# A change to a kernel

A Trainium2 kernel in raw Bass. Each change is traced through the code before it is run; then its result is given, and at the end why.

## The inputs

From the reference program:

~~~python
D_MODEL = 1024
BATCH = 1
SEQ = 512
DEPTH = 2
N_META = 16
D_MIX = D_MODEL
D_CONV = D_MIX // 2
CONV_WIDTH = 31
N_HEADS = 8
HEAD_DIM = 64
D_ATTN = N_HEADS * HEAD_DIM
N_IDX_HEADS = 8
IDX_DIM = 64
TOPK_MAX = 256
ROPE_THETA = 10000.0
Q_BLOCK = 64
POS_BLOCK = 128
LN_EPS = 1e-5
IDX_SCALE = IDX_DIM ** -0.5
IDX_W_SCALE = N_IDX_HEADS ** -0.5
DEEPNORM_ALPHA = (2.0 * DEPTH) ** 0.25
DEEPNORM_BETA = (8.0 * DEPTH) ** -0.25
IN_SIZES = [D_CONV, D_CONV, D_CONV, D_ATTN, D_ATTN, D_ATTN, D_ATTN,
            N_IDX_HEADS * IDX_DIM, IDX_DIM, N_IDX_HEADS]
D_IN = sum(IN_SIZES)
IN_SPLITS = [sum(IN_SIZES[:i + 1]) for i in range(len(IN_SIZES) - 1)]
DEPTH_2 = 1
GRID_W = 64
N_Q_HEADS = 8
N_KV_HEADS = 2
GQA_GROUP = N_Q_HEADS // N_KV_HEADS
ATTN_WIDTH = N_Q_HEADS * HEAD_DIM
KV_WIDTH = N_KV_HEADS * HEAD_DIM
Q_BLOCK_2 = 128
AXIAL_DIM = HEAD_DIM // 2
CHUNK = 128
N_GROUPS = 8
GMLP_WIDTH = 512
GROUP_DIM = GMLP_WIDTH // N_GROUPS
N_BRANCHES = 2
EPS = 1e-6
def setup_inputs(seed=0):
    out = dict(first_inputs(seed))
    for name, value in second_inputs(seed + 1).items():
        if name != "x":
            out[name + "_2"] = value
    return out
def setup_inputs(seed=0):
    import zlib
    import numpy as np
    out = dict(_drawn_inputs(seed))
    spreads = {}
    factors = {'conv_b': 8.0,
     'conv_ln_g': 8.0,
     'conv_ln_b': 8.0,
     'post_ln_g': 3.804,
     'post_ln_b': 3.414,
     'q_gain_2': 22.035,
     'k_gain_2': 8.0,
     'ln_v_gain_2': 23.06,
     'ln_v_bias_2': 57.509,
     'b_spatial_2': 22.08,
     'b_merge_2': 8.0}
    for name, (base, spread) in spreads.items():
        noise = np.random.default_rng([zlib.crc32(name.encode()), seed]).standard_normal(out[name].shape)
        drawn = base * np.exp(spread * noise) if base else spread * noise
        out[name] = __import__('jax').numpy.asarray(drawn.astype(out[name].dtype))
    for name, factor in factors.items():
        out[name] = (out[name] * factor).astype(out[name].dtype)
    return out
~~~

## The kernel

This version passes the check below. Parts that the changes do not touch are left out, as marked.

~~~python
from contextlib import ExitStack
import numpy as np
import concourse.bass as bass
from concourse import mybir
ALU = mybir.AluOpType
ACT = mybir.ActivationFunctionType
F32 = mybir.dt.float32
F32R = mybir.dt.float32r
BF16 = mybir.dt.bfloat16
P = 128
D = 1024
KD = D // P
SEQ = 512
META = 16
L = META + SEQ
PAD = 30
TAP_COUNT = PAD + 1
DC = 512
CT = DC // P
HEADS = 8
HD = 64
TOPK = 132
DEPTH = 2
ALPHA = (2.0 * DEPTH) ** 0.25
# ... lines 25 to 33 left out
GD = DC // GROUPS
START = [0, 16, 144, 272, 400]
SIZE = [16, 128, 128, 128, 128]
END = [s + n for s, n in zip(START, SIZE)]
TILES = range(5)
MAIN = range(1, 5)
# ... lines 40 to 46 left out
RING = 4
# ... lines 48 to 62 left out
        for half in range(2):
# ... lines 64 to 68 left out
                blocks.append(((l, "wo", n, half), BLOCK, (l, "wo", n, tiles[-1])))
            uses.extend((l, "wo", n, t) for t in tiles)
# ... lines 71 to 76 left out
            uses.extend((l, "wo", n, t) for t in tiles if (n, t) < (1, 3) and t < 4)
# ... lines 78 to 89 left out
        uses.extend((l, name, c, half) for half in range(2) for c in range(CT))
# ... lines 91 to 117 left out
BLOCKS, USES = weight_stream()
NUMBER = {key: n for n, (key, _, _) in enumerate(BLOCKS)}
# ... lines 120 to 147 left out
}
OUTPUT_AT = {
    0: ((23, 0, 0, "A"), (24, 0, 1, "B"), (26, 1, 0, "A"), (28, 1, 1, "B"), (30, 0, 2, "A"), (33, 1, 2, "A"),
        (36, 0, 3, "A")),
    1: ((19, 0, 1, "A"), (20, 1, 1, "B"), (26, 0, 2, "A"), (27, 1, 2, "A"), (29, 0, 3, "A")),
}
POST_AT = {0: ((0, 30), (1, 32), (2, 35)), 1: ((1, 27), (2, 29))}
OUTPUT_CONV_AT = {0: 39, 1: 31}
OUTPUT_BANK = ("A", "B")
SPLITS_AT = {
    0: ((0, ("zc", 0)), (2, ("zc", 2)), (4, ("wo", 0, 0)), (6, ("wo", 1, 0)), (16, ("wo", 0, 1)), (20, ("wo", 1, 1))),
    1: ((0, ("zc", 0)), (2, ("zc", 2)), (4, ("wo", 0, 0)), (6, ("wo", 1, 0)), (12, ("wo", 0, 1)), (14, ("wo", 1, 1))),
}
# ... lines 161 to 170 left out
def attention_extras(l):
    tiles = list(query_tiles(l))
    n = len(attention_items(l))
    todo = {engine: [[] for _ in range(n)] for engine in ("pe", "act", "dve_middle", "dve", "pool")}
# ... lines 175 to 182 left out
    for t, i, forth, back in CONV_AT[l]:
# ... lines 184 to 191 left out
        todo["pool"][i + 5].append(("lo", "conv", t))
    for j, t in enumerate(tiles[:-1]):
        i = (j + 1) * HEADS + 1
        todo["dve_middle"][i].append(("y", "attn", t))
        todo["act"][i].append(("hi", "attn", t))
        todo["pool"][i + 1].append(("lo", "attn", t))
    for i, key in SPLITS_AT[l]:
        for half in range(2):
            todo["act"][i + half].append(("split", NUMBER[(l, *key)], half))
# ... lines 201 to 206 stand in the diff
        todo["pool"][i].append(("deviation", "post", t))
        todo["dve"][i + 1].append(("post", t))
        if l == DEPTH - 1:
            todo["act"][i + 1].append(("square", t))
            todo["pool"][i + 1].append(("input", t))
    todo["pe"][OUTPUT_CONV_AT[l]].append(("wo conv", 0))
    return todo
Y_SLOT = {"attn": 0, "conv": 1}
SHIFT_USES = [(l, name, c) for l in range(DEPTH)
              for name, c in [("g", 0), ("g", 1)] + [("qi", c) for c in range(CT)] + [("ki", 0), ("g", 2), ("g", 3)]
              + [(name, c) for name in ("q", "k") for c in range(CT)]]
SHIFT_AT = {use: n for n, use in enumerate(SHIFT_USES)}
class Signal:
    def __init__(self, sem, counted):
        self.sem = sem
        self.counted = counted
        self.steps = {}
    def mark(self, step):
        assert step not in self.steps, step
        self.steps[step] = len(self.steps) + 1
        return self.sem
    def at(self, step):
        if self.counted is None:
            return 1
        return self.counted[step]
def build(nc, io, counted):
    with ExitStack() as ctx:
# ... lines 234 to 236 left out
        def signal(name):
            s = Signal(ctx.enter_context(nc.semaphore(name)), counted[name] if counted else None)
            signals[name] = s
            return s
        where = [1152]
        def sb(name, shape, dtype=F32, at=None):
            size = 2 if dtype == BF16 else 4
            n = size
            for s in shape[1:]:
                n *= s
            n = -(-n // 32) * 32
            offset = where[0] if at is None else at
            if at is None:
                where[0] += n
            return nc.alloc_sbuf_tensor_at(name, shape, dtype, offset=offset)
        whi = [sb(f"w_hi{i}", [P, BLOCK], F32R) for i in range(RING)]
# ... lines 253 to 260 stand in the diff
        COS_AT = where[0]
        cos = sb("cos", [P, L])
        sin = sb("sin", [P, L])
        vec = sb("vec", [P, V_COUNT])
        bmerge = sb("b_merge_half", [P, 2 * KD])
# ... lines 266 to 304 left out
        pt_meta = [pt[0][0:META, SEQ:SEQ + P], pt[1][0:META, SEQ:SEQ + P],
                   sb("probs_t2_meta", [P, P], at=U_AT + 8 * 560 + 128)[0:META, :],
                   sb("probs_t3_meta", [P, P], at=U_AT + 8 * 560 + 640)[0:META, :]]
        square = sb("square", [P, D], at=SC_AT)
        KI_AT = where[0]
        ki = sb("k_idx", [P, L])
        mask = sb("mask", [P, SCORES + 16], BF16)
        WIT_AT = where[0]
        wit = sb("w_idx_t", [P, L])
        e = [sb(f"exps{i}", [P, L]) for i in range(4)]
        yt = [sb(f"y_part{i}", [P, CT, P]) for i in range(2)]
        SL_AT = where[0]
        sl = [sb(f"conv_affine{i}", [P, CT, P]) for i in range(2)]
        TH_AT = where[0]
        th = [sb("conv_tanh0", [P, CT, P], at=KI_AT), sb("conv_tanh1", [P, CT, P])]
# ... lines 320 to 325 stand in the diff
        k2_hi = sb("k2_hi", [P, 2, SEQ], F32R)
        TABLES_AT = where[0]
        c2 = sb("axial_cos", [P, 4, HD])
        s2 = sb("axial_sin", [P, 4, HD])
        qg = sb("q_gain", [P, HD])
        kg = sb("k_gain", [P, HD])
        assert where[0] <= ACC_AT
        wst = sb("w_spatial_t", [P, GROUPS, P])
        lnv_g = sb("ln_v_g", [P, DC])
# ... lines 335 to 343 left out
        where[0] = QI_AT - 4 * CT * SEQ
# ... lines 345 to 364 left out
        bank = {x: ctx.enter_context(nc.psum_tensor(f"psum_{x}", [P, 2, 512], F32)) for x in "ABCD"}
# ... lines 366 to 377 left out
        weights_minus = signal("weights_minus")
        weights_lo = [ctx.enter_context(nc.semaphore(f"weights_lo{i}")) for i in range(RING)]
        first_lo = signal("first_lo")
        psum_full = signal("psum_full")
        act_took = signal("act_took")
        dve_took = signal("dve_took")
        hi_made = signal("hi_made")
        lo_made = signal("lo_made")
        part_lo = signal("part_lo")
        exp_made = signal("exp_made")
        small_made = signal("small_made")
        u_made = signal("u_made")
        tap_done = signal("tap_done")
        rope_cos = signal("rope_cos")
        rope_sin = signal("rope_sin")
        rope_made = signal("rope_made")
        score_added = signal("score_added")
        causal_done = signal("causal_done")
        topk_max = signal("topk_max")
        topk_marked = signal("topk_marked")
        mask_made = signal("mask_made")
        rsum_made = signal("rsum_made")
        probs_made = signal("probs_made")
        y_made = signal("y_made")
        stats_made = signal("stats_made")
        dve_step = signal("dve_step")
        rstd_made = signal("rstd_made")
        pool_step = signal("pool_step")
# ... lines 406 to 408 left out
        def taken(use):
            if use[1] in ("O", "O2"):
                return y_made.sem, y_made.at((use[0], "attn", use[2]))
# ... lines 412 to 442 left out
                sp.wait_ge(y_made.sem, y_made.at((DEPTH - 1, "conv", 4)))
# ... lines 444 to 478 left out
        def _(act):
            def split_hi(n, part=None):
# ... lines 481 to 487 left out
                got = act.activation(wlo[n % RING][:, a:b], raw[n % RING][:, a:b], ACT.Copy, scale=-1.0)
# ... lines 489 to 493 left out
            def full(use):
                act.wait_ge(psum_full.sem, psum_full.at(use))
                return psum(use)
# ... lines 497 to 510 left out
            def take_channels(l, name, c):
# ... lines 512 to 521 left out
                else:
                    dst = {"qi": qi, "q": q, "k": k}[name]
                    if name == "qi" and l == 1 and c == 0:
                        act.wait_ge(y_made.sem, y_made.at((0, "attn", 4)))
# ... lines 526 to 529 left out
                    for s in range(4):
                        o = 32 * (s ^ 1)
                        got = act.activation(pair(buf[32 * s:32 * s + 32, first:L]), ps[o:o + 32], ACT.Copy)
# ... lines 533 to 535 left out
            def take_index_keys(l):
# ... lines 537 to 543 left out
                for s in range(2):
                    o = 32 * (s ^ 1)
                    got = act.activation(pair(buf[32 * s:32 * s + 32, :]), ps[o:o + 32], ACT.Copy)
                got.then_inc(act_took.mark(use), 1)
                next_blocks(use)
            def index_weights(l):
                use = (l, "wT", 0)
                ps = full(use)
                act.activation(widx[:, :, :], ps[:, 0, 0:4 * HEADS].rearrange("p (t x) -> p t x", t=4),
                               ACT.Copy, scale=IDX_W_SCALE).then_inc(act_took.mark(use), 1)
            def index_relu(l, first):
                for t, hd in [(t, first + odd) for t in INDEX_ORDER for odd in range(2)]:
# ... lines 556 to 564 left out
                    act.activation(dst, src, ACT.Relu, scale=IDX_SCALE).then_inc(act_took.mark(use), 1)
            def gate_tanh(l, name, c, half):
                use = (l, name, c, half)
                a, b = column_halves(META if l else 0)[half]
                if l == 1 and name == "zc":
                    act.wait_ge(y_made.sem, y_made.at((0, "conv", 4)))
                act.activation({"za": za, "zc": zc}[name][:, c, a:b], full(use)[:, 0, 0:b - a], ACT.Tanh, scale=0.5) \
                    .then_inc(exp_made.mark(use), 1)
# ... lines 573 to 579 stand in the diff
                n = SIZE[t]
                act.wait_ge(dve_took.sem, dve_took.at((l, "S", t, hd)))
                act.activation(e[i % 4][0:n, 0:END[t]], e[i % 4][0:n, 0:END[t]], ACT.Exp, scale=-1.0,
                               bias=nmax[0:n, i % 4:i % 4 + 1],
                               accum_out=psums[0:n, i % 4:i % 4 + 1]).then_inc(exp_made.mark((l, i)), 1)
            def take_probs_t(l, i):
                t, hd = items[l][i]
                n = SIZE[t]
                use = (l, "PT", t, hd)
                act.wait_ge(psum_full.sem, psum_full.at(use))
                dst = pt[i % 4]
                if t == 0:
                    act.activation(dst[0:META, 0:n], bank["A"][0:META, 0, 0:n], ACT.Copy).then_inc(act_took.mark(use), 1)
                elif t < 4:
                    act.activation(dst[:, 0:t * P + n], bank["A"][:, 0, 0:t * P + n], ACT.Copy) \
                        .then_inc(act_took.mark(use), 1)
                else:
                    act.activation(dst[:, 0:t * P], bank["A"][:, 0, 0:t * P], ACT.Copy)
                    act.activation(pt_meta[i % 4][:, 0:n], bank["B"][0:META, 1, 0:n], ACT.Copy) \
                        .then_inc(act_took.mark(use), 1)
            def y_hi(l, part, t):
                c = 0 if part == "conv" else CT
                j = Y_SLOT[part]
# ... lines 603 to 608 stand in the diff
                if t - 2 in query_tiles(l):
                    act.wait_ge(y_made.sem, y_made.at((l, "conv", t - 2)))
                n = SIZE[t]
                for c in range(CT):
                    at = l * CT + c
                    got = act.activation(sl[t % 2][:, c, 0:n], ps[:, 0, c * P:c * P + n], ACT.Identity,
                                         scale=vec[:, V_CLNG + at:V_CLNG + at + 1], bias=vec[:, V_CLNB + at:V_CLNB + at + 1])
                got.then_inc(act_took.mark(use), 1)
                act.wait_ge(act_took.sem, act_took.at(use))
# ... lines 618 to 648 left out
            for l in range(DEPTH):
# ... lines 650 to 664 left out
                    if i == 0:
                        index_weights(l)
                    index_relu(l, 2 * i)
                    next_blocks((l, name, c))
                for name in ("q", "k"):
                    for c in range(CT):
                        take_channels(l, name, c)
                for t in TILES:
                    take_v(l, t)
                for gate in GATES_AHEAD:
                    gate_tanh(l, *gate)
                todo = extras[l]["act"]
                n = len(items[l])
                def woven(i):
                    for op in todo[i]:
                        if op[0] in ("za", "zc"):
                            gate_tanh(l, *op)
                        elif op[0] == "affine":
                            conv_affine(l, op[1])
                        elif op[0] == "split":
# ... lines 685 to 690 stand in the diff
                exps(l, 1)
                for i in range(0, n, 2):
                    take_probs_t(l, i)
# ... lines 694 to 743 left out
            def take_qk_t(t):
# ... lines 745 to 748 left out
                for odd in range(2):
                    part = slice(HD * odd, HD * odd + HD)
                    act.activation(q2[t // 2][part, :, t % 2, odd, :],
                                   ps[part, 0, :].rearrange("p (c n) -> p c n", n=P), ACT.Copy)
                for g in range(2):
                    for s in range(2):
                        got = act.activation(k2_hi[HD * s:HD * s + HD, g, P * t:P * t + P],
# ... lines 756 to 777 left out
                    act.wait_ge(y_made.sem, y_made.at((2, "attn", t)))
# ... lines 779 to 822 left out
                act.wait_ge(dve_took.sem, dve_took.at((2, "wo", 1, t)))
# ... lines 824 to 826 left out
        def _(pool):
# ... lines 828 to 841 left out
            def part_low(l, part, t):
                n = SIZE[t]
                c = 0 if part == "conv" else CT
                pool.wait_ge(hi_made.sem, hi_made.at((l, part, t)))
                pool.tensor_tensor(xlo[:, c:c + CT, START[t]:END[t]], yt[Y_SLOT[part]][:, :, 0:n],
                                   xhi[:, c:c + CT, START[t]:END[t]].bitcast(F32), ALU.subtract) \
                    .then_inc(part_lo.mark((l, part, t)), 1)
            def ln_deviation(step, t, rows):
                pool.wait_ge(stats_made.sem, stats_made.at(step))
# ... lines 851 to 856 left out
            pool.memset(mask[0:META, MASK0_AT:MASK0_AT + META], 0.0).then_inc(set_up.mark("mask"), 1)
# ... lines 858 to 865 left out
            for l in range(DEPTH):
                for use in USES[USES.index((l, "a", 0)):USES.index((l, "q", 0))]:
                    next_blocks(use)
                for t in INDEX_ORDER:
                    a = SCORE_AT[t] + START[t]
                    pool.wait_ge(score_added.sem, score_added.at((l, HEADS - 1, t)))
                    pool.affine_select(out=score[:, a:a + P], in_=score[:, a:a + P], compare_op=ALU.is_ge,
                                       fill=FILL, base=0, pattern=[[-1, P]], channel_multiplier=1) \
# ... lines 874 to 879 stand in the diff
                    pool.affine_select(out=mask[:, a:a + P], in_=mask[:, a:a + P], compare_op=ALU.is_ge,
                                       fill=HIDE, base=0, pattern=[[-1, P]], channel_multiplier=1) \
                        .then_inc(causal_done.mark((l, "mask", t)), 1)
                for ops in extras[l]["pool"]:
                    for op in ops:
                        if op[0] == "deviation":
                            ln_deviation((l, *op[1:]), op[2], SIZE[op[2]])
                        elif op[0] == "weights":
# ... lines 888 to 902 left out
            def unit_scale(name, t):
                h0, h1 = (0, HEADS) if name == "q" else (HEADS, HEADS + 2)
                step = (2, name, t)
                pool.wait_ge(stats_made.sem, stats_made.at(step))
                pool.tensor_scalar(squares[:, t, h0:h1], squares[:, t, h0:h1], 1.0 / HD, EPS, ALU.mult, ALU.add) \
                    .then_inc(pool_step.mark(step), 1)
# ... lines 909 to 935 left out
        def _(pe):
# ... lines 937 to 939 left out
            def claim(use, buf, banks=(0, 1)):
                before = {last_use[buf, b] for b in banks if (buf, b) in last_use}
                for prev in sorted(before, key=str):
                    pe.wait_ge(*taken(prev))
                for b in banks:
                    last_use[buf, b] = use
                psum_of.setdefault(use, (buf, banks[0]))
                return bank[buf][:, banks[0]:banks[-1] + 1, :]
            def next_buf(kind):
                turn[kind] += 1
                return kind[turn[kind] % 2]
            def weights(n):
                if 0 < n < BY_DVE:
                    pe.wait_ge(first_lo.sem, first_lo.at(n))
                elif n:
                    pe.wait_ge(weights_lo[n % RING], 16 * (n // RING + (n % RING >= BY_DVE)))
                return whi[n % RING], wlo[n % RING]
# ... lines 957 to 964 left out
            def product(ps, w, cols, at, pieces):
                for kt in range(KD):
                    for wp, xp in PASSES:
                        for i, a, b in pieces:
                            mm = pe.matmul(ps[0:cols, i, 0:b - a], w[wp][:, kt, at:at + cols], x[xp][:, kt, a:b],
# ... lines 970 to 974 left out
            def channels(l, name, c, buf=None):
# ... lines 976 to 979 left out
                product(ps, w, cols, at, pieces).then_inc(psum_full.mark(use), 1)
            def gate_half(l, name, c, half, buf):
# ... lines 982 to 985 left out
                product(ps, w, cols, at, ((0, a, b),)).then_inc(psum_full.mark(use), 1)
            def rows(use, first_block, act_parts, c0, n_blocks, width=DC, at=0, kts=4, waits=None, banks=None):
                ps = claim(use, *(banks or (next_buf("AB"),)))
                for half in range(n_blocks):
                    w = [part[:, :].rearrange("p (k c) -> p k c", k=kts) for part in weights(first_block + half)]
                    for kk in range(kts):
                        kt = half * kts + kk
                        if waits:
                            waits(kt)
                        for wp, xp in PASSES:
# ... lines 996 to 1001 stand in the diff
                pe.wait_ge(act_took.sem, act_took.at((l, "ki", 0)))
                for t in MAIN:
                    mm = pe.transpose(ps[:, 0, (t - 1) * HEADS:t * HEADS], wit[HD:HD + HEADS, START[t]:END[t]],
                                      ident[HD:HD + HEADS, HD:HD + HEADS])
                mm.then_inc(psum_full.mark(use), 1)
            def logits(uses, banks, qs, ks_of, hd, t):
# ... lines 1008 to 1012 left out
                for i, (a, b) in enumerate(pieces):
                    for odd in range(2):
                        s = HD * odd
                        mm = pe.matmul(banks[odd][0:SIZE[t], i, 0:b - a], qs[s:s + HD, hd // 2, START[t]:END[t]],
                                       ks_of[s:s + HD, a:b], start=True, stop=True)
                        if i == len(pieces) - 1:
                            mm.then_inc(psum_full.mark(uses[odd]), 1)
# ... lines 1020 to 1035 left out
            def turn_probs(l, i):
# ... lines 1037 to 1046 left out
                if t < 4:
                    meta = main[0:META, 0, t * P:t * P + n]
                else:
                    meta = bank["B"][0:META, 1, 0:n]
                pe.transpose(meta, src[0:n, 0:META], ident[0:n, 0:n]).then_inc(psum_full.mark(use), 1)
            def probs_times_v(l, i):
                t, hd = items[l][i]
                n = SIZE[t]
# ... lines 1055 to 1060 stand in the diff
                        src = pt[i % 4 + odd]
                        if j == 0:
                            keys = v[0:META, 0, col:col + HD]
                            probs = src[0:META, t * P:t * P + n] if t < 4 else pt_meta[i % 4 + odd][:, 0:n]
                        else:
                            keys, probs = v[:, j, col:col + HD], src[:, (j - 1) * P:(j - 1) * P + n]
                        mm = pe.matmul(ps[s:s + HD, 0, hd // 2 * P:hd // 2 * P + n], keys, probs,
                                       start=(j == 0), stop=(j == t))
                if hd == HEADS - 2:
                    mm.then_inc(psum_full.mark(use), 1)
            def turn_conv(l, t, buf):
# ... lines 1072 to 1074 left out
                for c in range(CT):
                    pe.wait_ge(tap_done.sem, tap_done.at((l, c, TAP_COUNT - 1)))
                    mm = pe.transpose(ps[0:n, 0, c * P:c * P + P], acc[:, c, START[t]:END[t]], ident[:, :])
                mm.then_inc(psum_full.mark(use), 1)
            def turn_conv_back(l, t, buf):
# ... lines 1080 to 1082 left out
                pe.wait_ge(dve_took.sem, dve_took.at((l, "fwd", t)))
                for c in range(CT):
                    mm = pe.transpose(ps[:, 0, c * P:c * P + n], cnorm[t][0:n, c * P:c * P + P], ident[0:n, 0:n])
                mm.then_inc(psum_full.mark(use), 1)
            def turn_rows(l, t):
                use = (l, "xT", t)
                ps = claim(use, next_buf("CD"))
                n = SIZE[t]
                pe.wait_ge(normed.sem, normed.at((l, "x", t)))
                src = h[0:n, t, :] if l == 0 else hn[t % 2][0:n, :]
                for kt in range(KD):
                    mm = pe.transpose(ps[:, kt // 4, kt % 4 * P:kt % 4 * P + n], src[:, kt * P:kt * P + P], ident[0:n, 0:n])
                mm.then_inc(psum_full.mark(use), 1)
            def output_half(l, n, half, t, ps):
                part = ("conv", "attn")[half]
                for tt in ((0, 1) if t == 0 else (t,)):
                    pe.wait_ge(part_lo.sem, part_lo.at((l, part, tt)))
# ... lines 1100 to 1105 stand in the diff
                return mm
            def output_rows(l, n, t, buf, bank_=1):
                use = (l, "wo", n, t)
                ps = claim(use, buf, (bank_,))[:, 0, :]
                mm = output_half(l, n, 0, t, ps)
                if (n, t) == (1, 3):
                    mm.then_inc(psum_full.mark((l, "wo", 1, 3, "conv")), 1)
                output_half(l, n, 1, t, ps).then_inc(psum_full.mark(use), 1)
            def output_conv(l, n):
                ps = claim((l, "wo", n, 4), OUTPUT_BANK[n], (1,))[:, 0, :]
                output_half(l, n, 0, 4, ps).then_inc(psum_full.mark((l, "wo", n, 4, "conv")), 1)
            def output_attn(l, n):
                output_half(l, n, 1, 4, bank[OUTPUT_BANK[n]][:, 1, :]).then_inc(psum_full.mark((l, "wo", n, 4)), 1)
            def x_ready(l, t):
                pe.wait_ge(dve_took.sem, dve_took.at((l, "xT", t)))
            for l in range(DEPTH):
                if l == 0:
# ... lines 1123 to 1126 left out
                    def term(c, kt, wp, xp):
                        for i, a, b in pieces:
                            mm = pe.matmul(banks[c][0:cols, i, 0:b - a], w[wp][:, kt, P * c:P * c + cols], x[xp][:, kt, a:b],
# ... lines 1130 to 1138 left out
                    for c in (0, 1):
                        for kt in range(KD):
# ... lines 1141 to 1145 left out
                            mm = term(c, kt, 1, 0)
                        mm.then_inc(psum_full.mark(uses[c]), 1)
                    channels(0, "g", 0)
                else:
# ... lines 1150 to 1164 left out
                    for use, ps, w, cols, at, second in (started[0], started[2], started[1]):
                        product(ps, w, cols, at, (second,)).then_inc(psum_full.mark(use), 1)
# ... lines 1167 to 1170 left out
                beside, index_buf[0] = next_buf("AB"), "AB"[(turn["AB"] + 1) % 2]
                for i, (name, c) in enumerate(BESIDE_INDEX):
                    channels(l, name, c, buf=beside)
                    if i == 0:
                        index_weights(l)
                    index_scores(l, 2 * i)
# ... lines 1177 to 1183 stand in the diff
                for gate, buf in zip(GATES_AHEAD, GATE_BANKS_AHEAD):
                    gate_half(l, *gate, buf)
                for c in range(CT):
                    pe.wait_ge(rope_made.sem, rope_made.at((l, "q", c)))
                    pe.wait_ge(rope_made.sem, rope_made.at((l, "k", c)))
                def woven(i):
                    for op in todo[i]:
                        if op[0] in ("za", "zc"):
                            gate_half(l, *op, "AB"[op[1] % 2])
# ... lines 1193 to 1229 left out
            def turn_qk(t):
# ... lines 1231 to 1234 left out
                for c in range(5):
                    mm = pe.transpose(ps[:, c // 4, c % 4 * P:c % 4 * P + P], src[:, c * P:c * P + P], ident[:, :])
                mm.then_inc(psum_full.mark(use), 1)
            def mix_positions(pair_):
# ... lines 1239 to 1243 left out
                for i in range(2):
                    g = 2 * pair_ + i
                    mm = pe.matmul(ps[:, i, 0:4 * GD], wst[:, g, :], vv[:, :, g * GD:g * GD + GD], start=True, stop=True)
                mm.then_inc(psum_full.mark(use), 1)
            def turn_mlp(t):
# ... lines 1249 to 1252 left out
                for c in range(CT):
                    mm = pe.transpose(ps[:, 0, c * P:c * P + P], ug[:, t, c * P:c * P + P], ident[:, :])
# ... lines 1255 to 1263 left out
            def turn_probs2(i):
# ... lines 1265 to 1268 left out
                for j in range(4):
                    mm = pe.transpose(ps[:, 0, j * P:j * P + P], e2[i % 3][:, j * P:j * P + P], ident[:, :])
                mm.then_inc(psum_full.mark(use), 1)
            def probs_times_v2(i):
# ... lines 1273 to 1276 left out
                for j in range(4):
                    for odd in range(2):
                        s = HD * odd
                        mm = pe.matmul(ps[s:s + HD, 0, hd // 2 * P:hd // 2 * P + P], v2[:, j, g * HD:g * HD + HD],
                                       pt2[odd][:, j * P:j * P + P], start=(j == 0), stop=(j == 3))
                mm.then_inc(psum_full.mark((2, "PV2", t, hd + 1)), 1)
            def branch(name, d, buf=None):
# ... lines 1284 to 1288 left out
                for kt in range(CT):
                    for wp, xp in PASSES:
                        mm = pe.matmul(ps[:, 0, :], w[wp][:, kt, d % 4 * P:d % 4 * P + P], parts[xp][:, kt, :],
# ... lines 1292 to 1330 left out
                        pe.wait_ge(lo_made.sem, lo_made.at((2, "attn", t)))
# ... lines 1332 to 1339 left out
        def _(dve):
            def full(use):
                dve.wait_ge(psum_full.sem, psum_full.at(use))
                return psum(use)
# ... lines 1344 to 1350 left out
            def conv(l, first, last):
                x0 = META if l else 0
                for c, tap in TAPS[first:last]:
# ... lines 1354 to 1357 left out
                    if tap == 0:
                        dve.wait_ge(u_made.sem, u_made.at((l, c)))
                        b = vec[:, V_CONVB + l * CT + c:V_CONVB + l * CT + c + 1]
                        got = dve.tensor_scalar(dst, src, w, b, ALU.mult, ALU.add)
                    else:
                        dve.wait_ge(tap_done.sem, tap_done.at((l, c, tap - 1)))
                        got = dve.scalar_tensor_tensor(dst, src, w, dst, ALU.mult, ALU.add)
# ... lines 1365 to 1381 left out
            def add_scores(l, first):
                if first == 0:
                    dve.wait_ge(act_took.sem, act_took.at((l, "wT", 0)))
                for t, hd in [(t, first + odd) for t in INDEX_ORDER for odd in range(2)]:
# ... lines 1386 to 1389 left out
                    if hd == 0:
                        got = dve.tensor_scalar(dst, src, w, 0.0, ALU.mult, ALU.add)
                    else:
                        dve.wait_ge(score_added.sem, score_added.at((l, hd - 1, t)))
                        got = dve.scalar_tensor_tensor(dst, src, w, dst, ALU.mult, ALU.add)
# ... lines 1395 to 1419 left out
            def conv_stats(l, t):
                ps = full((l, "fwd", t))
                n = SIZE[t]
                step = (l, "conv", t)
                dve.bn_stats(stats[0:n, t, 0, :], ps[0:n, 0, :]).then_inc(dve_step.mark(step), 1)
                dve.wait_ge(dve_step.sem, dve_step.at(step))
                dve.bn_aggr(meanvar[0:n, t, :], stats[0:n, t, 0, :]).then_inc(stats_made.mark(step), 1)
            def conv_norm(l, t):
                use = (l, "fwd", t)
                n = SIZE[t]
                dve.wait_ge(stats_made.sem, stats_made.at((l, "conv", t)))
                dve.wait_ge(rstd_made.sem, rstd_made.at((l, "conv", t)))
                dve.tensor_scalar(cnorm[t][0:n, :], psum(use)[0:n, 0, :], meanvar[0:n, t, 0:1], rstd[0:n, t:t + 1],
                                  ALU.subtract, ALU.mult).then_inc(dve_took.mark(use), 1)
            def masked_logits(l, i):
                t, hd = items[l][i]
                n = SIZE[t]
                use = (l, "S", t, hd)
                ps = full(use)
                if hd == 0 and t:
# ... lines 1440 to 1445 stand in the diff
                if END[t] <= 512:
                    src = ps[0:n, 0, 0:END[t]]
                else:
                    src, m, dst = ps[0:n, 0:2, 0:END[t] // 2], pair(m), pair(dst)
                dve.tensor_tensor_reduce(dst, src, m, -SCALE, 3.0e38, ALU.add, ALU.min,
                                         nmax[0:n, i % 4:i % 4 + 1]).then_inc(dve_took.mark(use), 1)
            def normalise(l, i):
# ... lines 1453 to 1457 left out
                dve.tensor_scalar(e[i % 4][0:n, 0:END[t]], e[i % 4][0:n, 0:END[t]], rsums[0:n, i % 4:i % 4 + 1], None,
                                  ALU.mult).then_inc(probs_made.mark((l, i)), 1)
            y_parts = {}
            def gate(l, name, c, half):
# ... lines 1462 to 1465 left out
                dve.scalar_tensor_tensor(dst, dst, 1.0, psum(use)[:, 0, 0:b - a], ALU.add, ALU.mult) \
                    .then_inc(dve_took.mark(use), 1)
            def y_part(l, part, t):
                n = SIZE[t]
                j = Y_SLOT[part]
                if j in y_parts:
                    dve.wait_ge(part_lo.sem, part_lo.at(y_parts[j]))
                y_parts[j] = (l, part, t)
                dst = yt[j][:, :, 0:n]
                if part == "attn":
# ... lines 1476 to 1478 left out
                    dve.wait_ge(dve_took.sem, dve_took.at((l, "za", CT - 1, 0 if END[t] <= middle else 1)))
                    dve.scalar_tensor_tensor(dst, ps[:, 0, :].rearrange("p (c n) -> p c n", n=P)[:, :, 0:n], 0.5,
                                             za[:, :, START[t]:END[t]], ALU.mult, ALU.mult) \
                        .then_inc(y_made.mark((l, part, t)), 1)
                else:
                    z = sl[t % 2][:, :, 0:n]
                    dve.wait_ge(exp_made.sem, exp_made.at((l, "tanh", t)))
                    dve.scalar_tensor_tensor(z, th[t % 2][:, :, 0:n], 1.0, z, ALU.add, ALU.mult) \
                        .then_inc(dve_step.mark((l, "silu", t)), 1)
                    dve.wait_ge(dve_step.sem, dve_step.at((l, "silu", t)))
                    _, middle = column_halves(META if l else 0)[0]
                    dve.wait_ge(dve_took.sem, dve_took.at((l, "zc", CT - 1, 0 if END[t] <= middle else 1)))
                    dve.scalar_tensor_tensor(dst, z, 0.25, zc[:, :, START[t]:END[t]], ALU.mult, ALU.mult) \
                        .then_inc(y_made.mark((l, part, t)), 1)
            def residual(l, half, t):
                use = (l, "wo", half, t)
                n = SIZE[t]
                ps = full(use)
# ... lines 1497 to 1504 stand in the diff
                n = SIZE[t]
                dve.wait_ge(dve_step.sem, dve_step.at((l, "post", 1, t)))
                dve.bn_aggr(meanvar[0:n, t, :], stats[0:n, t, :, :].rearrange("p a b -> p (a b)")) \
                    .then_inc(stats_made.mark((l, "post", t)), 1)
            def post_norm(l, t):
                n = SIZE[t]
                step = (l, "post", t)
                row = h[0:n, t, :]
                dve.wait_ge(stats_made.sem, stats_made.at(step))
                dve.wait_ge(ln_loaded, 32 * (l + 1))
                dve.scalar_tensor_tensor(row, row, meanvar[0:n, t, 0:1], ln_g[0:n, :], ALU.subtract, ALU.mult) \
                    .then_inc(dve_step.mark((l, "gain", t)), 1)
                dve.wait_ge(dve_step.sem, dve_step.at((l, "gain", t)))
                dve.wait_ge(rstd_made.sem, rstd_made.at(step))
                out = dve.scalar_tensor_tensor(row, row, rstd[0:n, t:t + 1], ln_b[0:n, :], ALU.mult, ALU.add)
                out.then_inc(normed.mark((l, "x" if l < DEPTH - 1 else "h", t)), 1)
            def second_input(t):
                l = DEPTH - 1
                dve.wait_ge(normed.sem, normed.at((l, "h", t)))
                if t > 2:
                    dve.wait_ge(psum_full.sem, psum_full.at((l, "xT", t - 2)))
# ... lines 1526 to 1552 left out
            for l in range(DEPTH):
# ... lines 1554 to 1567 left out
                todo = [("q", c) for c in range(CT)] + [("k", c) for c in range(CT)]
# ... lines 1569 to 1574 left out
                middle, todo = extras[l]["dve_middle"], extras[l]["dve"]
# ... lines 1576 to 1638 left out
            def gained_tables(dst_c, dst_s, g, factor, name):
# ... lines 1640 to 1642 left out
                for half in range(2):
                    for s in range(2):
                        a, b = half * AXIAL + s * 16, half * AXIAL + (1 - s) * 16
                        gp = g[:, b:b + 16].rearrange("p (o d) -> p o d", o=1).broadcast_to([P, 4, 16])
                        got = dve.scalar_tensor_tensor(dst_s[:, :, a:a + 16], s2[:, :, a:a + 16], factor, gp,
# ... lines 1648 to 1651 left out
            def qk_squares(t, name):
                h0, h1 = (0, HEADS) if name == "q" else (HEADS, HEADS + 2)
                row, step = qrow[t][:, h0:h1, :], (2, name + "sq", t)
# ... lines 1655 to 1661 left out
            def qk_rows(t):
# ... lines 1663 to 1671 left out
                for h0, h1, gc, gs in ((0, 8, gcq, gsq), (8, 10, gck, gsk)):
# ... lines 1673 to 1675 left out
                    for half in range(2):
                        for s in range(2):
                            a, b = half * AXIAL + s * 16, half * AXIAL + (1 - s) * 16
                            sb_ = gs[:, t, a:a + 16].rearrange("p (o d) -> p o d", o=1).broadcast_to([P, nh, 16])
                            got = dve.tensor_tensor(qtmp[:, h0:h1, a:a + 16], row[:, h0:h1, b:b + 16], sb_, ALU.mult)
# ... lines 1681 to 1751 left out
                    dve.wait_ge(lo_made.sem, lo_made.at((2, "attn", t - 2)))
# ... lines 1753 to 1756 left out
                dve.wait_ge(hi_made.sem, hi_made.at((2, "attn", t)))
# ... lines 1758 to 1839 left out
    for where in (pos // GRID_W, pos % GRID_W):
# ... lines 1841 to 1855 left out
    at = dict(zip(names, np.cumsum([0] + sizes)))
# ... lines 1857 to 1918 left out
~~~

## The check

Each version is built for the chip and then run in the instruction-level simulator with its race detector on. The run must end, and the outputs must be finite and agree with the reference within bounds. A version can fail by a data race, a semaphore race, a deadlock, NaN or inf, wrong values, a read of memory that it has not written, or a refusal by the build. The simulator fills memory that was never written with NaN and refuses most reads of bytes that still belong to an earlier tile.

## Change 1, to the kernel above

~~~diff
--- before.py
+++ after.py
@@ -201,6 +201,8 @@
         todo["pool"][i + 1].append(("weights", NUMBER[(l, *key)]))
     for i, part, t, buf in OUTPUT_AT[l]:
         todo["pe"][i].append(("wo", part, t, buf))
+        if t == 0:
+            todo["act"][i].append(("meta", part))
         todo["dve"][i + 1].append(("residual", part, t))
     for t, i in POST_AT[l]:
         todo["dve"][i].append(("aggregate", t))
@@ -253,8 +255,10 @@
         RAW_AT = where[0]
         raw = [sb(f"w_raw{i}", [P, BLOCK]) for i in range(RING)]
         wlo = [sb(f"w_lo{i}", [P, BLOCK], F32R, at=RAW_AT + 4 * BLOCK * i) for i in range(RING)]
+        X_AT = where[0]
         xhi = sb("x_hi", [P, KD, L], F32R)
         xlo = sb("x_lo", [P, KD, L], F32R)
+        xboth = sb("x_hi_lo", [P, 2, KD, L], F32R, at=X_AT)
         H_AT = where[0]
         h = sb("h", [P, 5, D])
         ident = sb("ident", [P, P])
@@ -320,6 +324,7 @@
         gain = sb("norm_gain", [P, D], at=SL_AT)
         square_early = sb("square_early", [P, D], BF16, at=TH_AT)
         cnorm[0] = sb("conv_normed0", [P, DC], at=WIT_AT)
+        meta_low = sb("meta_low", [P, DC], at=WIT_AT)
         assert where[0] <= nc.sbuf_usable_end, where[0]
         where[0] = BLOCK2_AT
         v2 = sb("v2", [P, 4, 2 * HD])
@@ -573,7 +578,10 @@
             def take_v(l, t):
                 use = (l, "v", t)
                 ps = full(use)
-                act.activation(v[0:SIZE[t], t, :], ps[0:SIZE[t], 0, :], ACT.Copy).then_inc(act_took.mark(use), 1)
+                got = act.activation(v[0:SIZE[t], t, :], ps[0:SIZE[t], 0, :], ACT.Copy)
+                if t == 0:
+                    got = act.activation(e[3][0:META, 0:DC], ps[32:32 + META, 0, :], ACT.Copy)
+                got.then_inc(act_took.mark(use), 1)
                 next_blocks(use)
             def exps(l, i):
                 t, hd = items[l][i]
@@ -603,6 +611,12 @@
                 act.wait_ge(y_made.sem, y_made.at((l, part, t)))
                 act.activation(xhi[:, c:c + CT, START[t]:END[t]], yt[j][:, :, 0:SIZE[t]], ACT.Copy) \
                     .then_inc(hi_made.mark((l, part, t)), 1)
+            def take_meta_low(l, part):
+                use = (l, "wo", part, 0)
+                ps = full(use)
+                if part == 1:
+                    act.wait_ge(dve_took.sem, dve_took.at((l, "wo", 0, 0)))
+                act.activation(meta_low[0:META, :], ps[32:32 + META, 0, :], ACT.Copy).then_inc(act_took.mark(use), 1)
             def conv_affine(l, t):
                 use = (l, "back", t)
                 ps = full(use)
@@ -685,6 +699,8 @@
                             split_hi(*op[1:])
                         elif op[0] == "square":
                             squares(op[1], square_early)
+                        elif op[0] == "meta":
+                            take_meta_low(l, op[1])
                         else:
                             y_hi(l, *op[1:])
                 exps(l, 0)
@@ -874,6 +890,9 @@
                         .then_inc(causal_done.mark((l, "score", t)), 1)
                 for use in USES[USES.index((l, "q", 0)):USES.index((l, "za", 0, 0))]:
                     next_blocks(use)
+                pool.wait_ge(act_took.sem, act_took.at((l, "v", 0)))
+                pool.tensor_tensor(v[0:META, 0, :], v[0:META, 0, :], e[3][0:META, 0:DC], ALU.add) \
+                    .then_inc(pool_step.mark((l, "v", 0)), 1)
                 for t in MAIN:
                     a = SCORE_AT[t] + START[t]
                     pool.wait_ge(mask_made.sem, mask_made.at((l, t)))
@@ -996,6 +1015,17 @@
                             mm = pe.matmul(ps[:, 0, 0:width], act_parts[xp][:, kt, c0:c0 + P], w[wp][:, kk, at:at + width],
                                            start=(kt == 0 and wp + xp == 0), stop=(kt == KD - 1 and wp == 1))
                 mm.then_inc(psum_full.mark(use), 1)
+            def meta_product(ps, kt, whi_, wlo_):
+                pe.matmul(ps[0:64, :], xboth[:, :, kt, 0:32], whi_, start=kt == 0, stop=kt == KD - 1)
+                return pe.matmul(ps[0:32, :], xhi[:, kt, 0:32], wlo_, start=False, stop=kt == KD - 1)
+            def meta_values(l):
+                use = (l, "v", 0)
+                ps = claim(use, next_buf("AB"))[:, 0, :]
+                for half in range(2):
+                    w = [part[:, :].rearrange("p (k c) -> p k c", k=4) for part in weights(NUMBER[(l, "v", 0)] + half)]
+                    for kk in range(4):
+                        mm = meta_product(ps, 4 * half + kk, w[0][:, kk, :], w[1][:, kk, :])
+                mm.then_inc(psum_full.mark(use), 1)
             def index_weights(l):
                 use = (l, "wT", 0)
                 ps = claim(use, next_buf("CD"))
@@ -1055,6 +1085,8 @@
                 use = (l, "O", t)
                 ps = claim(use, "B", (0,)) if hd == 0 else bank["B"]
                 pe.wait_ge(act_took.sem, act_took.at((l, "PT", t, hd + 1)))
+                if i == 0:
+                    pe.wait_ge(pool_step.sem, pool_step.at((l, "v", 0)))
                 for j in [0] + list(range(1, t + 1)):
                     for odd in range(2):
                         s, col = HD * odd, (hd + odd) * HD
@@ -1100,6 +1132,9 @@
                 w = [block_[:, :].rearrange("p (k c) -> p k c", k=4) for block_ in weights(NUMBER[(l, "wo", n, half)])]
                 for kk in range(4):
                     kt = half * 4 + kk
+                    if t == 0:
+                        mm = meta_product(ps, kt, w[0][:, kk, :], w[1][:, kk, :])
+                        continue
                     for wp, xp in PASSES:
                         mm = pe.matmul(ps, x[xp][:, kt, START[t]:START[t] + P], w[wp][:, kk, 0:DC],
                                        start=(kt == 0 and wp + xp == 0), stop=(kt == KD - 1 and wp == 1))
@@ -1177,7 +1212,8 @@
                 for name in ("q", "k"):
                     for c in range(CT):
                         channels(l, name, c)
-                for t in TILES:
+                meta_values(l)
+                for t in MAIN:
                     rows((l, "v", t), NUMBER[(l, "v", 0)], x, START[t], 2)
                 todo = extras[l]["pe"]
                 n = len(items[l])
@@ -1440,6 +1476,8 @@
                     dve.wait_ge(causal_done.sem, causal_done.at((l, "mask", t)))
                 if i >= 4:
                     dve.wait_ge(psum_full.sem, psum_full.at((l, "PT", *items[l][i - 4])))
+                elif i == 3:
+                    dve.wait_ge(pool_step.sem, pool_step.at((l, "v", 0)))
                 a = SCORE_AT[t] if t else MASK0_AT
                 m = mask[0:n, a:a + END[t]]
                 dst = e[i % 4][0:n, 0:END[t]]
@@ -1497,8 +1535,13 @@
                 if l == 0 and half == 0:
                     dve.wait_ge(h_loaded, 32)
                 dst = h[0:n, t, half * 512:half * 512 + 512]
-                dve.scalar_tensor_tensor(dst, dst, ALPHA, ps[0:n, 0, :], ALU.mult, ALU.add) \
-                    .then_inc(dve_took.mark(use), 1)
+                got = dve.scalar_tensor_tensor(dst, dst, ALPHA, ps[0:n, 0, :], ALU.mult, ALU.add)
+                if t == 0:
+                    got.then_inc(dve_step.mark((l, "meta", half)), 1)
+                    dve.wait_ge(dve_step.sem, dve_step.at((l, "meta", half)))
+                    dve.wait_ge(act_took.sem, act_took.at(use))
+                    got = dve.tensor_tensor(dst, dst, meta_low[0:META, :], ALU.add)
+                got.then_inc(dve_took.mark(use), 1)
                 dve.wait_ge(dve_took.sem, dve_took.at(use))
                 dve.bn_stats(stats[0:n, t, half, :], dst).then_inc(dve_step.mark((l, "post", half, t)), 1)
             def aggregate(l, t):
~~~

### Trace

1. Hunks in order.
- Extras: `("meta", part)` joins ACT's list at the index of each `t == 0` output.
- Buffers: `xboth` [P,2,8,528] F32R lies over `xhi` and `xlo`; `meta_low` [P,512] lies at `WIT_AT`.
- `take_v`: for t=0 a second copy goes from PSUM rows 32:48 to `e[3][0:16, 0:512]`, and `act_took` moves to it.
- ACT `take_meta_low` and its dispatch: PSUM rows 32:48 to `meta_low`, with a new `act_took` mark.
- Pool: adds `e[3]` into `v[0:16, 0, :]` and marks `pool_step` (l,"v",0).
- PE: `meta_product` and `meta_values`, a `pool_step` wait in `probs_times_v`, a t=0 path in `output_half`, and the v loop starting at `MAIN`.
- DVE: a `pool_step` wait at i == 3, and a second add in `residual` for t=0.

2. Does `xboth` cover exactly the two tensors? `xhi` holds 8*528*4 = 16896 bytes per partition, and 16896/32 = 528 exactly, so `sb` adds no rounding. `xlo` starts at `X_AT + 16896`, which is index 1 of `xboth`'s second dimension. The slice `xboth[:, :, kt, 0:32]` gives 32 hi columns and then 32 lo columns, so 64 stationary columns. The partition is dim 0 and the step between halves is 4224 elements, inside a 16-bit step. The writers are those of `xhi` and `xlo`, on the same bytes.

3. The arithmetic. For kt=0, the matmul into `ps[0:64, :]` has start true; rows 0:32 receive hi*whi and rows 32:64 receive lo*whi. The second, `ps[0:32, :]` with `wlo`, has start false and adds hi*wlo to rows 0:32. A middle trip, kt=4 in half 1, starts nothing. At kt=7 both have stop true, and the second accumulates after the first's stop. The Trainium skill's PSUM page says the last flag has no observable effect and that start clears bits only in the written quadrants. Quadrants 0 and 1 are opened once, so rows 0:16 plus rows 32:48 equal the three old passes. The sum is complete.

4. Are the operands ready? For v, the old tile 0 product already read columns 0:128 of both parts; 0:32 is a subset. For wo, columns 0:32 reach into tile 1, and `for tt in ((0, 1) if t == 0 else (t,))` waits for `part_lo` of both tiles. Weights viewed as k=4 give width 512, as `w[0][:, kk, :]` needs. `meta_values` uses blocks NUMBER and NUMBER+1, like `rows` with `n_blocks` 2. The claim uses the same buffer pair and both banks, so the alternation is unchanged.

5. Does any reader touch PSUM rows no longer written? `take_v` reads 0:16 and 32:48; `residual` reads 0:16; `take_meta_low` reads 32:48. All lie within 0:64. ACT already moves blocks by 32 partitions in `take_channels`, and the new copy goes 32 to 0.

6. Can ACT and DVE collide in bank A, index 1, on (0,"wo",0,0)? DVE reads rows 0:16, quadrant 0, while ACT reads 32:48, quadrant 1. The PSUM page allows different quadrants of one bank at the same time. Release: DVE waits `act_took.at(use)` before the add that increments `dve_took`, so that count covers both readers. The `taken` line for wo is left out, but a later claim through `dve_took` is safe.

7. `meta_low` against its neighbours. It needs 2048 bytes and `wit` has 2112, so `e[0]` is untouched. The layer 0 transposes of `wit` on PE precede the attention phase, in which this runs. `cnorm[0]` at tile 0 is read by `turn_conv_back`; then come affine, tanh, y, hi, and `part_lo (0,"conv",0)`, for which the wo product waits, and ACT waits for that product. Part 1 overwrites part 0 only after `dve_took (0,"wo",0,0)`. Layer 1's `wit` comes from a ki product that needs tile 0's normalised row, later on DVE than both residuals. `OUTPUT_AT[1]` has no t=0 entry.

8. `residual` by hand, half 0: the scaled sum increments `dve_step` (0,"meta",0), DVE waits it, waits ACT, and adds `meta_low` in place; `dve_took` rises once. `bn_stats` then waits `dve_took`. Both SBUF inputs start at partition 0, so no different-quadrant case arises. The new keys are distinct from ("post", ...), ("gain", ...) and ("silu", ...).

9. Is there a cycle at i=23? PE issues the wo product at 23, ACT copies at 23, and DVE uses it at 24; part 1 is at 26, 26, 27. The product needs `part_lo` of attn tile 1, made by Pool at 18 from y and hi at 17. The wo splits for n=0 are at 4 and 16, for n=1 at 6 and 20. Part 1's wait is for DVE work at 24, before 26. The exact interleaving inside a pair is left out, but nothing printed makes the PE product wait for ACT work after entry 23.

10. The v correction. ACT's second copy carries the increment, and the FIFO engine ran the first one before it. Pool waits `act_took (l,"v",0)` and adds 16 by 512 in SBUF. PE waits `pool_step` at i=0, ahead of every later read of v tile 0 on that queue, layer 1 included, where item 0 is tile 1. `v` has no printed declaration; its matmul partner `pt_meta` is plain F32, which agrees with F32. Pool does this before the mask selects; its preceding `next_blocks` calls serve weight uses up to za, and ACT's `take_v` needs only PE, so no loop shows.

11. When is `e[3]` free again? DVE first writes it in `masked_logits` at i=3, and `elif i == 3` waits Pool's add. Items 0 to 2 use `e[0]` to `e[2]`. ACT's exp on it follows DVE's mark. That side closes.

12. And before the copy? `take_v` waits only for the v product. In layer 1, layer 0's last `e[3]` readers are PE transposes, long retired behind attention and the layer's normalisation. Within a layer, the rotation buffer `buf` in `take_channels` and the relu destinations are [P, L]-like scratch, and their declarations are left out. If the rotation used `e[3]` for k, the rope read would be unordered with this copy. No printed line puts them there, so the verdict cannot rest on it; it is the open risk.

13. Weighing. Layout, accumulation, quadrants, both buffer reuses and the new semaphore counts close on printed lines. The riskiest new access is ACT's write of `e[3]` in `take_v`: its following reuse is closed by `elif i == 3` with the `pool_step` wait, while its preceding reuse depends partly on unseen scratch placement. A data race there is the main alternative, and a build objection to the two-dimensional stationary operand is a smaller one. The forecast is a pass.

Verdict before the run: it passes the check (chance of passing: 72 in 100).

### Result

The version was refused by the build.

~~~text
AssertionError: matmul: the stationary operand (lhsT) lowers to [[8448, 128], [4224, 2], [1, 32]], which must be a [K, M] pattern with exactly one free dimension (got 3 dims including the partition dim); slice or rearrange lhsT so its free dims merge (the compiler back end: "RHS AP can only have one free dimension")
  line 954, in build: @block.tensor
  line 1215, in _: meta_values(l)
  line 1027, in meta_values: mm = meta_product(ps, 4 * half + kk, w[0][:, kk, :], w[1][:, kk, :])
  line 1019, in meta_product: pe.matmul(ps[0:64, :], xboth[:, :, kt, 0:32], whi_, start=kt == 0, stop=kt == KD - 1)
~~~

## Trying a fix

The message refuses `xboth[:, :, kt, 0:32]` as stationary operand: it lowers to [8448, 128], [4224, 2], [1, 32]. 8448 is the partition row, 2*8*528; 4224 = 8*528 separates `xhi` from `xlo`, so 32 columns at step 1 and two parts cannot merge into one free dimension. The change's `meta_product` set this off, reached first from `meta_values`; `output_half` has the same slip through that function. A repair needs low columns 32 places after high ones in one contiguous run. Storing pairs of kt as high, high, low, low, 16 columns each, gives every kt such a 48-column window in 1024 bytes. ACT can gather it at `WIT_AT`; `meta_low` then takes the next 1024 bytes as BF16. A third matmul would abandon the paired product.

~~~diff
--- before.py
+++ after.py
@@ -203,4 +203,6 @@
         todo["pe"][i].append(("wo", part, t, buf))
         if t == 0:
+            if part == 0:
+                todo["act"][i - 3].append(("gather",))
             todo["act"][i].append(("meta", part))
         todo["dve"][i + 1].append(("residual", part, t))
@@ -256,8 +258,6 @@
         raw = [sb(f"w_raw{i}", [P, BLOCK]) for i in range(RING)]
         wlo = [sb(f"w_lo{i}", [P, BLOCK], F32R, at=RAW_AT + 4 * BLOCK * i) for i in range(RING)]
-        X_AT = where[0]
         xhi = sb("x_hi", [P, KD, L], F32R)
         xlo = sb("x_lo", [P, KD, L], F32R)
-        xboth = sb("x_hi_lo", [P, 2, KD, L], F32R, at=X_AT)
         H_AT = where[0]
         h = sb("h", [P, 5, D])
@@ -325,5 +325,6 @@
         square_early = sb("square_early", [P, D], BF16, at=TH_AT)
         cnorm[0] = sb("conv_normed0", [P, DC], at=WIT_AT)
-        meta_low = sb("meta_low", [P, DC], at=WIT_AT)
+        meta_x = sb("meta_x", [P, KD // 2, 4 * META], F32R, at=WIT_AT)
+        meta_low = sb("meta_low", [P, DC], BF16, at=WIT_AT + 8 * KD * META)
         assert where[0] <= nc.sbuf_usable_end, where[0]
         where[0] = BLOCK2_AT
@@ -612,4 +613,10 @@
                 act.activation(xhi[:, c:c + CT, START[t]:END[t]], yt[j][:, :, 0:SIZE[t]], ACT.Copy) \
                     .then_inc(hi_made.mark((l, part, t)), 1)
+            def gather_meta(l, kind):
+                for j in range(KD // 2):
+                    for o, src in ((0, xhi), (2 * META, xlo)):
+                        got = act.activation(meta_x[:, j, o:o + 2 * META].rearrange("p (b n) -> p b n", n=META),
+                                             src[:, 2 * j:2 * j + 2, 0:META].bitcast(F32), ACT.Copy)
+                got.then_inc(act_took.mark((l, "meta", kind)), 1)
             def take_meta_low(l, part):
                 use = (l, "wo", part, 0)
@@ -681,4 +688,5 @@
                     index_relu(l, 2 * i)
                     next_blocks((l, name, c))
+                gather_meta(l, "v")
                 for name in ("q", "k"):
                     for c in range(CT):
@@ -700,4 +708,8 @@
                         elif op[0] == "square":
                             squares(op[1], square_early)
+                        elif op[0] == "gather":
+                            for part in ("conv", "attn"):
+                                act.wait_ge(part_lo.sem, part_lo.at((l, part, 0)))
+                            gather_meta(l, "wo")
                         elif op[0] == "meta":
                             take_meta_low(l, op[1])
@@ -1017,8 +1029,10 @@
                 mm.then_inc(psum_full.mark(use), 1)
             def meta_product(ps, kt, whi_, wlo_):
-                pe.matmul(ps[0:64, :], xboth[:, :, kt, 0:32], whi_, start=kt == 0, stop=kt == KD - 1)
+                a = kt % 2 * META
+                pe.matmul(ps[0:3 * META, :], meta_x[:, kt // 2, a:a + 3 * META], whi_, start=kt == 0, stop=kt == KD - 1)
                 return pe.matmul(ps[0:32, :], xhi[:, kt, 0:32], wlo_, start=False, stop=kt == KD - 1)
             def meta_values(l):
                 use = (l, "v", 0)
+                pe.wait_ge(act_took.sem, act_took.at((l, "meta", "v")))
                 ps = claim(use, next_buf("AB"))[:, 0, :]
                 for half in range(2):
@@ -1130,4 +1144,6 @@
                 for tt in ((0, 1) if t == 0 else (t,)):
                     pe.wait_ge(part_lo.sem, part_lo.at((l, part, tt)))
+                if t == 0:
+                    pe.wait_ge(act_took.sem, act_took.at((l, "meta", "wo")))
                 w = [block_[:, :].rearrange("p (k c) -> p k c", k=4) for block_ in weights(NUMBER[(l, "wo", n, half)])]
                 for kk in range(4):
~~~

Each stationary window is now 48 adjacent elements, and rows 0:16 and 32:48 keep their meanings. The `v` gather follows the transposes of `wit`; the `wo` gather, at ACT entry 20, follows both tile 0 parts, and PE waits for each. New risks are unseen scratch sharing `WIT_AT`, a cycle between entry 20 and hidden interleaving, BF16 rounding of the small correction, and the `e[3]` reuse the build refusal may have hidden. Together they leave only a modest lead for passing. Chance of passing: 57 in 100.

The patched version stopped with an error in the simulator.

~~~text
RuntimeError: I-3488: start=False matmul into psum_B outside an open accumulation group in that PSUM bank (none started, already stopped, or the data belongs to another group): missing start=True?
~~~

### A second try, on top of the first

The run shows that the first fault is gone: the 48-column stationary window was built, and another fault that it hid now shows. The message refuses I-3488, a `start=False` matmul into `psum_B` outside an open accumulation group. In `meta_product` both matmuls had `stop=kt == KD - 1`. At kt=7 the wide one stops the group, and the narrow one, start false, follows into rows 0:32 of it. The old passes stopped only on `wp == 1`, the last. Change 1 brought the double stop in, for `meta_values` and the `wo` product alike. Only the last matmul may stop, and it should name the same rows, or 32:48 stay open. Using the `meta_x` window for `wlo` too gives both matmuls rows 0:48; rows 32:48 gain lo*wlo, a true term of the full product.

~~~diff
--- before.py
+++ after.py
@@ -1030,6 +1030,7 @@
             def meta_product(ps, kt, whi_, wlo_):
                 a = kt % 2 * META
-                pe.matmul(ps[0:3 * META, :], meta_x[:, kt // 2, a:a + 3 * META], whi_, start=kt == 0, stop=kt == KD - 1)
-                return pe.matmul(ps[0:32, :], xhi[:, kt, 0:32], wlo_, start=False, stop=kt == KD - 1)
+                both = meta_x[:, kt // 2, a:a + 3 * META]
+                pe.matmul(ps[0:3 * META, :], both, whi_, start=kt == 0, stop=False)
+                return pe.matmul(ps[0:3 * META, :], both, wlo_, start=False, stop=kt == KD - 1)
             def meta_values(l):
                 use = (l, "v", 0)
~~~

All sixteen matmuls of a meta product now name rows 0:48; the first starts the group and only the sixteenth stops it, so nothing follows a stop and no row stays open when ACT or DVE reads. No buffer or semaphore count changes. The remaining risks lie later in the run: unseen scratch at `WIT_AT` or `e[3]`, the wait at ACT entry 20, and the BF16 correction. The forecast leans towards a pass. Chance of passing: 62 in 100.

The patched version passed the check.

The run confirms that the merged window builds and that the group now closes once; it passes, though it was not run on a chip. The two patches together cure both faults. The first try's "one contiguous run" is stricter than the message, which asks for one free dimension. The patches give up the narrow second product, the FP32 `meta_low`, and some freedom of PE, which now waits for ACT's gathers. Entry 20 and the use of `WIT_AT` rested on left-out lines. The second try moved the stop and changed the named rows together, so neither edit was tested alone, nor was the claim that rows 32:48 would otherwise "stay open".

## Why change 1 failed

Two rules that matter here come from messages. The stationary operand of a matmul, the DoubleRow modes apart, takes exactly one free dimension once its free dims have merged; this one alone decided the printed result of the change. For these matmuls the simulator also requires, as its message puts it, that one with `start=False` find a group in its PSUM bank that is open and not yet stopped; `meta_product` at `kt == KD - 1` breaks this too, as its first matmul already stops the group. Before the change, `act_parts[xp][:, kt, c0:c0 + P]` kept to one `kt` of one buffer, and `wp == 1` in the stop condition kept the stop off the earlier passes.

On a chip. The build refuses this version, so no program exists and nothing reaches a chip.

The trace in hindsight. Step 2 went wrong. It worked out that "the step between halves is 4224 elements, inside a 16-bit step" and closed on that. Encoding range and byte coverage were tested; the number of free dimensions of a stationary operand was not. The products printed before the change keep one there, so the new shape should have stayed an open legality question. Step 13 named this objection and ranked it the smaller one, behind a race for which step 12 had no printed line.

Step 3's sum is sound as arithmetic, but it saw that "the second accumulates after the first's stop" and let it pass because the last flag has no observable effect on hardware. The check also includes the simulator, which refused that order once the build went through. Step 6's quadrant reasoning fits the patched version, which keeps ACT's copy of rows 32:48 beside DVE's read of rows 0:16 and passed; that overlap was not tested alone.

To carry over. When a change feeds a matmul a new stationary slice, write out its `[step, count]` list and confirm that everything after the partition merges into one free dimension (the DoubleRow modes apart); a step that fits its field does not make the operand legal. Then list the start and stop flags in issue order and confirm that only the group's last matmul stops it, because the simulator holds the kernel to that even where the stop flag has no observable effect on hardware.
